# A change to a kernel

A Trainium2 kernel in Tile. Each change is traced through the code before it is run; then its result is given, and at the end why.

## The inputs

From the reference program:

~~~python
D_MODEL = 2048
BATCH = 1
SEQ = 512
DEPTH = 1
DEC_BATCH = 8
DEC_SEQ = 1
PAST_LEN = 4096
PAGE_SIZE = 128
HEAD_DIM = 64
D_MIX = D_MODEL
D_ATTN = D_MIX // 2
D_CONV = D_MIX - D_ATTN
N_HEADS = D_ATTN // HEAD_DIM
CONV_GROUPS = D_CONV // HEAD_DIM
CONV_WIDTH = 3
D_FF = 4 * D_MODEL
DILATED_CONFIGS = ((128, 1), (512, 4), (2048, 16))
ATTN_WINDOW = max(w for w, _ in DILATED_CONFIGS)
N_BUCKETS = 32
MAX_DISTANCE = 2048
Q_BLOCK = 128
EPS = 1e-6
ATTN_SCALE = HEAD_DIM ** -0.5
D_IN = 3 * D_ATTN + 3 * D_CONV
kernel_name = "hymba_dilated_swa_shortconv_decoder_step"
_drawn_inputs = setup_inputs
def setup_inputs(seed: int = 0) -> dict:
    key = jax.random.key(seed)
    ks = jax.random.split(key, 17)
    wb = min(ATTN_WINDOW, PAST_LEN)
    f32 = jnp.float32
    def nrm(k, shape, scale=1.0):
        return jax.random.normal(k, shape, f32) * scale
    return {
        "x_prompt": nrm(ks[0], (BATCH, SEQ, D_MODEL)),
        "x_sample": nrm(ks[1], (DEC_BATCH, DEC_SEQ, D_MODEL)),
        "state_attn_k": nrm(ks[2], (DEPTH, DEC_BATCH, wb, N_HEADS, HEAD_DIM)),
        "state_attn_v": nrm(ks[3], (DEPTH, DEC_BATCH, wb, N_HEADS, HEAD_DIM)),
        "state_conv": nrm(ks[4], (DEPTH, DEC_BATCH, CONV_WIDTH - 1, D_CONV)),
        "rel_bias": nrm(ks[5], (N_BUCKETS, N_HEADS), 0.5),
        "norm_mix": 1.0 + nrm(ks[6], (DEPTH, D_MODEL), 0.05),
        "w_in": nrm(ks[7], (DEPTH, D_MODEL, D_IN), D_MODEL ** -0.5),
        "q_norm": 1.0 + nrm(ks[8], (DEPTH, HEAD_DIM), 0.05),
        "k_norm": 1.0 + nrm(ks[9], (DEPTH, HEAD_DIM), 0.05),
        "conv_w": nrm(ks[10], (DEPTH, CONV_WIDTH, D_CONV), CONV_WIDTH ** -0.5),
        "attn_out_norm": 1.0 + nrm(ks[11], (DEPTH, D_ATTN), 0.05),
        "conv_out_norm": 1.0 + nrm(ks[12], (DEPTH, D_CONV), 0.05),
        "w_out": nrm(ks[13], (DEPTH, D_MIX, D_MODEL), D_MIX ** -0.5),
        "norm_mlp": 1.0 + nrm(ks[14], (DEPTH, D_MODEL), 0.05),
        "w_up": nrm(ks[15], (DEPTH, D_MODEL, D_FF), D_MODEL ** -0.5),
        "w_down": nrm(ks[16], (DEPTH, D_FF, D_MODEL), 0.8 * D_FF ** -0.5),
    }
def setup_inputs(seed=0):
    import zlib
    import numpy as np
    out = dict(_drawn_inputs(seed))
    spreads = {}
    factors = {}
    for name, (base, spread) in spreads.items():
        noise = np.random.default_rng([zlib.crc32(name.encode()), seed]).standard_normal(out[name].shape)
        drawn = base * np.exp(spread * noise) if base else spread * noise
        out[name] = __import__('jax').numpy.asarray(drawn.astype(out[name].dtype))
    for name, factor in factors.items():
        out[name] = (out[name] * factor).astype(out[name].dtype)
    return out
~~~

## The kernel

This version passes the check below. Parts that the changes do not touch are left out, as marked.

~~~python
import math
from collections import deque
from functools import partial
from itertools import chain
from contextlib import ExitStack
import numpy as np
import concourse.bass as bass
import concourse.tile as tile
from concourse import mybir
from concourse._compat import with_exitstack
import concourse._compat as _compat
def _warn_once_fixed(msg, *args, **kwargs):
    kwargs.pop("level", None)
    pass
_compat.warn_once_per_call_stack = _warn_once_fixed
_compat.log.warn_once_per_call_stack = _warn_once_fixed
try:
    import concourse.bass as _b
    _b.log.warn_once_per_call_stack = _warn_once_fixed
except Exception:
    pass
F32 = mybir.dt.float32
F32R = mybir.dt.float32r
AF = mybir.ActivationFunctionType
OP = mybir.AluOpType
AX = mybir.AxisListType
D = 2048
SEQ = 512
NB = 8
TOK = SEQ + NB
HT = TOK // 2
H = 16
E = 64
DA = H * E
FF = 8192
WB = 2048
KT = D // 128
EPS = 1e-6
NEG = -1e30
N_BUCKETS = 32
CONFIGS = ((128, 1), (512, 4), (2048, 16))
LN_EXP_SET = 6
# ... lines 43 to 45 left out
GROUPS = ((1920, 1, 128), (1536, 4, 96), (0, 16, 96))
NP = (128, 97, 96)
GOFF = (0, 128, 225)
NKEY = 321
def _buckets(dist):
    n_exact = N_BUCKETS // 2
    dist = np.asarray(dist)
    large = n_exact + (np.log(np.maximum(dist, 1) / n_exact) / np.log(2048 / n_exact)
                       * (N_BUCKETS - n_exact)).astype(np.int32)
    large = np.minimum(large, N_BUCKETS - 1)
    return np.where(dist < n_exact, dist, large).astype(np.int32)
def _count(d):
    return sum(1 for w, s in CONFIGS if d >= 0 and d <= w and d % s == 0)
def _dist_constants(dists):
    oh = np.zeros((N_BUCKETS, len(dists)), np.float32)
    lc = np.full((len(dists),), NEG, np.float32)
    bk = _buckets(np.maximum(dists, 0))
    for i, d in enumerate(dists):
        n = _count(d)
        if n:
            oh[bk[i], i] = 1.0
            lc[i] = math.log(n)
    return oh, lc
@with_exitstack
def hymba_kernel(ctx, tc, xT, wi, wo, wu, wd, state_k, state_v, sconv, relb, relrep, ohp, lcp, ohd, lcd,
                 gains, qkg, convw, yT, okT, ovT, ocp, oks, ovs, ocs):
    nc = tc.nc
    V, S, P, T, SP = nc.vector, nc.scalar, nc.gpsimd, nc.tensor, nc.sync
    cst = ctx.enter_context(tc.tile_pool(name="cst", bufs=1))
    sl = ctx.enter_context(tc.tile_pool(name="sl", bufs=3))
    wk = ctx.enter_context(tc.tile_pool(name="wk", bufs=1))
    dr = ctx.enter_context(tc.tile_pool(name="dr", bufs=1, space=bass.MemoryType.DRAM))
    p1 = ctx.enter_context(tc.tile_pool(name="p1", bufs=2, space=bass.MemoryType.PSUM))
    p2_scope = ExitStack()
    p2 = p2_scope.enter_context(tc.tile_pool(name="p2", bufs=2, space=bass.MemoryType.PSUM))
    ctx.enter_context(tc.manual_schedule())
    S.add_instruction(mybir.InstLoadActFuncSet(name=nc.get_next_instruction_name(),
                                               act_func_set_id=LN_EXP_SET, ins=[], outs=[]))
    def wt(shape=(128, 2, HT), name="w"):
        return wk.tile(list(shape), F32, name=name, tag="w", bufs=16)
    def gt(shape, name="g"):
        return wk.tile(list(shape), F32, name=name, tag="g", bufs=4)
    def flat(t):
        return t.rearrange("p a b -> p (a b)")
    R0 = cst.tile([128, 2, 8, 2, HT], F32R, name="R0")
    R1 = cst.tile([128, 2, 8, 2, HT], F32R, name="R1")
    R2 = cst.tile([128, 2, 8, 2, HT], F32R, name="R2", tag="R2")
    R3 = cst.tile([128, 8, 2, HT], F32, name="R3", tag="R3")
    R0f, R1f, R2f = (r.rearrange("p a b c d -> p (a b c d)") for r in (R0, R1, R2))
    stream = []
    stream += [wi[0, 0], wi[8, 0], wi[0, 1], wi[8, 1]]
# ... lines 97 to 100 left out
    NS = len(stream)
    raws, his, los = {}, {}, {}
    pos = [0]
    LA = 2
    CL = (WB - 1) * DA // 16
    CC = CL // 23
    copies = [(src, dst, b, i) for b in range(NB) for src, dst in ((state_k, oks), (state_v, ovs)) for i in range(23)]
    copies = deque(copies)
    def copy_chunk():
        if copies:
            src, dst, b, i = copies.popleft()
            a = bass.AP(tensor=src.tensor, offset=src.offset + (b * WB + 1) * DA + i * CC, ap=[[CL, 16], [1, CC]])
            o = bass.AP(tensor=dst.tensor, offset=dst.offset + b * WB * DA + i * CC, ap=[[CL, 16], [1, CC]])
            SP.dma_start(o, a)
    def load(i):
        if i < NS and i not in raws:
            raws[i] = sl.tile([128, 8, 128], F32, name="raw", bufs=3)
            SP.dma_start(raws[i], stream[i])
    def split_part(i, h):
        S.activation(his[i][:, h], raws[i][:, h], AF.Copy)
        V.tensor_tensor(los[i][:, h], raws[i][:, h], his[i][:, h].bitcast(F32), OP.subtract)
    def split(i):
        if i < NS and i not in his:
            load(i)
            his[i] = sl.tile([128, 8, 128], F32R, name="whi")
            los[i] = sl.tile([128, 8, 128], F32R, name="wlo")
            split_part(i, slice(0, 8))
            del raws[i]
    def next_half():
        i = pos[0]
        pos[0] += 1
        split(i)
        split(i + 1)
        load(i + LA + 1)
        if i >= 12 and not 46 <= i < 96:
            copy_chunk()
            if i % 5 == 0:
                copy_chunk()
        return his.pop(i), los.pop(i)
    bg, bgn = deque(), deque()
    done = {"scores": 0}
    def advance(q):
        while q:
            try:
                next(q[0])
                return
            except StopIteration:
                q.popleft()
    def step():
        for e in bgn:
            e[0] -= 1
        if bgn and bgn[0][0] < 0 and done["scores"] >= bgn[0][1]:
            try:
                next(bgn[0][2])
            except StopIteration:
                bgn.popleft()
        advance(bg)
    def drain():
        while bg or bgn:
            step()
    def wait(n):
        for _ in range(n):
            yield
    def mm():
        return p1.tile([128, 2, 512], F32, name="mm", bufs=2)
    def wtile():
        return p2.tile([128, 512], F32, name="pw", bufs=3)
    def stile():
        return p2.tile([128, 512], F32, name="pS", bufs=1)
    def block(ps, wh, wl, k, xh, xl, start, stop, bgs=True):
        for n, (a, b) in enumerate(((wh, xh), (wh, xl), (wl, xh))):
            for t in range(2):
                T.matmul(ps[t][:, :HT] if isinstance(ps, tuple) else ps[:, t, :HT], a[:, k, :], b[:, t, :],
                         start=start and n == 0, stop=stop and n == 2)
                if bgs and (n, t) in ((1, 0), (2, 1)):
                    step()
        if bgs and k == 3:
            split(pos[0] + 1)
    g_all = cst.tile([128, 3, KT], F32, name="g_all")
    S.dma_start(g_all, gains)
    xt = {}
    def load_x(k):
        xt[k] = wt(name="xt")
        SP.dma_start(xt[k], xT[:, k])
    load_x(0)
    for i in range(2):
        raws[i] = sl.tile([128, 8, 128], F32, name="raw", bufs=3)
    for h in range(2):
        for i in range(2):
            SP.dma_start(raws[i][:, 4 * h:4 * h + 4], stream[i][:, 4 * h:4 * h + 4])
        load_x(1 + 2 * h)
        load_x(2 + 2 * h)
    load_x(5)
    load(2)
    load_x(6)
    load_x(7)
    qkgt = cst.tile([128, 2], F32, name="qkgt")
    relt = cst.tile([32, H], F32, name="relt")
    cwt = cst.tile([128, 3, 8], F32, name="cwt")
    sct = cst.tile([128, 8, 2, NB], F32, name="sct")
    ident = cst.tile([128, 128], F32, name="ident")
    P.memset(ident, 1.0)
    P.affine_select(ident, ident, pattern=[[-1, 128]], compare_op=OP.is_equal, fill=0.0, base=0,
                    channel_multiplier=1)
    bd = cst.tile([128, 128], F32R, name="bd")
    V.memset(bd.bitcast(F32), 0.0)
    V.memset(bd[0:64, 0:64].bitcast(F32), 1.0 / E)
    V.memset(bd[64:128, 64:128].bitcast(F32), 1.0 / E)
    ones_d = cst.tile([128, 128], F32, name="ones_d")
    V.memset(ones_d, 1.0 / D)
    ones_a = cst.tile([128, 128], F32, name="ones_a")
    V.memset(ones_a, 1.0 / DA)
    sel = cst.tile([128, 256], F32R, name="sel")
    V.memset(sel.bitcast(F32), 0.0)
    V.memset(sel[:, 127:128].bitcast(F32), 1.0)
    epst = cst.tile([128, 1], F32, name="epst")
    V.memset(epst, EPS)
    def rsqrt(out, st, tmp):
        S.activation(tmp, st, AF.Ln, bias=epst)
        S.activation(tmp, tmp, AF.Exp, scale=-0.5)
        V.scalar_tensor_tensor(out, st, EPS, tmp, op0=OP.add, op1=OP.mult)
        V.scalar_tensor_tensor(out, out, -0.5, tmp, op0=OP.mult, op1=OP.mult)
        V.scalar_tensor_tensor(out, out, 1.5, tmp, op0=OP.add, op1=OP.mult)
    def rstd_gen(out, accs, ones, lead=0):
        yield from wait(lead)
        for t in range(2):
            st = wtile()
            for i, acc in enumerate(accs):
                T.matmul(st[:, :HT], ones, acc[:, t, :], start=i == 0, stop=i == len(accs) - 1)
            tmp = wk.tile([128, HT], F32, name="h", bufs=4)
            rsqrt(out[:, t, :], st[:, :HT], tmp)
            yield
    def split_act(hi, lo, src, g):
        S.activation(hi, src, AF.Copy, scale=g)
        V.scalar_tensor_tensor(lo, src, g, hi.bitcast(F32), op0=OP.mult, op1=OP.subtract)
    def xg(k):
        r = R0 if k < 8 else R1
        return r[:, 0, k % 8], r[:, 1, k % 8]
    accs = [wt(name="acc") for _ in range(2)]
    ps0 = [mm(), mm()]
    def x_tile(k):
        if k + 8 < KT:
            load_x(k + 8)
        x = xt.pop(k)
        hi, lo = xg(k)
        split_act(hi, lo, x, g_all[:, 0, k:k + 1])
        acc = accs[k % 2]
        sq = acc if k < 2 else wt(name="sq")
        if k < 2:
            P.tensor_tensor(sq, x, x, OP.mult)
        else:
            S.activation(sq, x, AF.Square)
            V.tensor_tensor(acc, acc, sq, OP.add)
    rstd = wt(name="rstd")
    for i in range(2):
        his[i] = sl.tile([128, 8, 128], F32R, name="whi")
        los[i] = sl.tile([128, 8, 128], F32R, name="wlo")
    his[3], los[3] = (R2f[:, i * 1024:(i + 1) * 1024].rearrange("p (k n) -> p k n", k=8) for i in range(2))
    x_tile(0)
    for i in range(2):
        split_part(i, slice(0, 4))
    x_tile(1)
    for k in range(KT):
        if k + 2 < KT:
            x_tile(k + 2)
        if k == 0:
            for i in range(2):
                split_part(i, slice(4, 8))
                del raws[i]
            load(3)
        elif k == 3:
            split(2)
            load(4)
            for t_, src in ((qkgt, qkg), (relt, relb), (cwt, convw), (sct, sconv)):
                SP.dma_start(t_, src)
        elif k == 5:
            split_part(3, slice(0, 8))
            del raws[3]
            load(5)
        elif k == 9:
            split(4)
        if k == 15:
            for _ in rstd_gen(rstd, accs, ones_d):
                pass
        hi, lo = xg(k)
        for i in range(2):
            wi_ = i + (2 if k >= 8 else 0)
            block(ps0[i], his[wi_], los[wi_], k % 8, hi, lo, k == 0, k == KT - 1, bgs=False)
    for i in range(4):
        del his[i], los[i]
    pos[0] = 4
    V.tensor_scalar(qkgt[:, 0:1], qkgt[:, 0:1], E ** -0.5, None, op0=OP.mult)
    scr_rr = dr.tile([H, 640], F32, name="scr_rr")
    scr_T = dr.tile([128, 8, 2, 512], F32, name="scr_T")
    scr_qkv = dr.tile([NB, 3, DA], F32, name="scr_qkv")
    in_scr = set()
    def toeplitz(j):
        in_scr.add(j)
        SP.dma_start(scr_T[:, j].rearrange("p h c -> h p c"),
                     bass.AP(tensor=scr_rr.tensor, offset=scr_rr.offset + 2 * j * 640 + 127,
                             ap=[[640, 2], [-1, 128], [1, 512]]))
    def load_T(j):
        assert j in in_scr
        TB[j] = gt([128, 2, 512], name="T")
        SP.dma_start(TB[j], scr_T[:, j])
    def bias_gen():
        oh = gt([32, 640], name="oh")
        SP.dma_start(oh, ohp)
        lc = gt([H, 640], name="lc")
        SP.dma_start(lc, lcp)
        yield
        rr = gt([H, 640], name="rr")
        for t in range(2):
            st = wtile()
            T.matmul(st[:H, :320], relt, oh[:, t * 320:(t + 1) * 320], start=True, stop=True)
            V.tensor_tensor(rr[:, t * 320:(t + 1) * 320], st[:H, :320], lc[:, t * 320:(t + 1) * 320], OP.add)
            yield
        SP.dma_start(scr_rr, rr)
        yield from wait(8)
        toeplitz(0)
        toeplitz(1)
    bg.append(bias_gen())
    qh, ql, kh, kl = (R2f[:, i * TOK:(i + 1) * TOK] for i in range(4))
    pth = R2f[:, 2080:2080 + 2048].rearrange("p (s t) -> p s t", s=4)
    ptl = R2f[:, 4128:4128 + 2048].rearrange("p (s t) -> p s t", s=4)
    vh = R2f[:, 6176:6176 + 512].rearrange("p (s f) -> p s f", s=4)
    vl = R2f[:, 6688:6688 + 512].rearrange("p (s f) -> p s f", s=4)
    RAW, TB = {}, {}
    def norm_gen(j, raw, sq, gain, hi, lo, k_out):
        for t in range(2):
            st = wtile()
            for i in range(2):
                T.matmul(st[:, :HT], bd, sq[i][:, t, :], start=i == 0, stop=i == 1)
            yield from wait(3)
            r0 = wk.tile([128, HT], F32, name="h", bufs=4)
            S.activation(r0, st[:, :HT], AF.Ln, bias=epst)
            S.activation(r0, r0, AF.Exp, scale=-0.5)
            t1 = wk.tile([128, HT], F32, name="h", bufs=4)
            V.scalar_tensor_tensor(t1, st[:, :HT], EPS, r0, op0=OP.add, op1=OP.mult)
            V.scalar_tensor_tensor(raw[:, t, :], raw[:, t, :], gain, r0, op0=OP.mult, op1=OP.mult)
            V.scalar_tensor_tensor(t1, t1, -0.5, r0, op0=OP.mult, op1=OP.mult)
            V.scalar_tensor_tensor(raw[:, t, :], t1, 1.5, raw[:, t, :], op0=OP.add, op1=OP.mult)
            yield from wait(3)
        S.activation(hi, flat(raw), AF.Copy)
        V.tensor_tensor(lo, flat(raw), hi.bitcast(F32), OP.subtract)
        if k_out is not None:
            SP.dma_start(k_out, flat(raw)[:, :SEQ])
        done["norm", j] = done.get(("norm", j), 0) + 1
    def attn_gen(j):
        while done.get(("norm", j)) != 2:
            yield
        if j not in TB:
            load_T(j)
        yield from wait(1 if j else 10)
        st = wtile()
        for i in range(3):
            T.transpose(st[:NB, i * 128:(i + 1) * 128], flat(RAW[i, j])[:, SEQ:], ident)
        yield from wait(3)
        stg = wt((NB, 3, 128), name="stg")
        S.activation(stg.rearrange("p a b -> p (a b)"), st[:NB, :384], AF.Copy)
        SP.dma_start(scr_qkv[:, :, j * 128:(j + 1) * 128], stg)
        st = wtile()
        for s in range(4):
            T.transpose(st[:, s * 128:(s + 1) * 128], flat(RAW[2, j])[:, s * 128:(s + 1) * 128], ident)
        yield from wait(3)
        sv = st.rearrange("p (s f) -> p s f", s=4)
        S.activation(vh, sv, AF.Copy)
        V.tensor_tensor(vl, sv, vh.bitcast(F32), OP.subtract)
        yield
        pt = {}
        def score(hp, tb):
            w = (tb + 1) * 128
            r = slice(hp * E, (hp + 1) * E)
            q = slice(tb * 128, (tb + 1) * 128)
            s = stile()
            for n, (a, b) in enumerate(((qh, kh), (qh, kl), (ql, kh))):
                T.matmul(s[:, :w], a[r, q], b[r, :w], start=n == 0, stop=n == 2)
            lg = wt((128, 512), name="lg")
            sm = wk.tile([128, 4], F32, name="sm", bufs=8)
            V.tensor_tensor_reduce(out=lg[:, :w], in0=s[:, :w], in1=TB[j][:, hp, 512 - w:], scale=1.0, scalar=-3e38,
                                   op0=OP.add, op1=OP.max, accum_out=sm[:, 0:1])
            V.tensor_scalar(sm[:, 1:2], sm[:, 0:1], -1.0, None, op0=OP.mult)
            S.activation(lg[:, :w], lg[:, :w], AF.Exp, bias=sm[:, 1:2], accum_out=sm[:, 2:3])
            pt[hp, tb] = lg, sm
        def norm_p(hp, tb):
            w = (tb + 1) * 128
            lg, sm = pt[hp, tb]
            V.reciprocal(sm[:, 3:4], sm[:, 2:3])
            V.tensor_scalar(lg[:, :w], lg[:, :w], sm[:, 3:4], None, op0=OP.mult)
        def trans(hp, tb):
            lg, sm = pt.pop((hp, tb))
            st = wtile()
            for s in range(tb + 1):
                T.transpose(st[:, s * 128:(s + 1) * 128], lg[:, s * 128:(s + 1) * 128], ident)
            sv = st.rearrange("p (s t) -> p s t", s=4)[:, :tb + 1]
            q = slice(tb * 128, (tb + 1) * 128)
            S.activation(pth[:, :tb + 1, q], sv, AF.Copy)
            V.tensor_tensor(ptl[:, :tb + 1, q], sv, pth[:, :tb + 1, q].bitcast(F32), OP.subtract)
        def pv(hp):
            st = wtile()
            for s in range(4):
                for n, (a, b) in enumerate(((vh, pth), (vh, ptl), (vl, pth))):
                    T.matmul(st[:, s * 128:], a[:, s, :], b[:, s, s * 128:], start=s == 0 and n == 0,
                             stop=s == 3 and n == 2, skip_group_check=True)
                yield
            r = slice(hp * E, (hp + 1) * E)
            S.activation(flat(R3[:, j])[r, :SEQ], st[r, :], AF.Copy)
            yield
        seq = [(hp, tb) for hp in range(2) for tb in range(4)]
        for n in range(len(seq) + 3):
            if n < len(seq):
                score(*seq[n])
            if 1 <= n <= len(seq):
                norm_p(*seq[n - 1])
            if n == len(seq) - 1:
                done["scores"] = j + 1
            yield from wait(3)
            if n == 7:
                yield from wait(3)
                if j < 6:
                    toeplitz(j + 2)
                yield from pv(0)
            if n >= 3:
                trans(*seq[n - 3])
            yield from wait(3)
        yield from wait(5)
        yield from pv(1)
    def ev_qkv(t, j, ps):
        raw = wt(name="raw")
        RAW[t, j] = raw
        if isinstance(ps, tuple):
            for h in range(2):
                V.tensor_tensor(raw[:, h], ps[h][:, :HT], rstd[:, h], OP.mult)
        else:
            V.tensor_tensor(raw, ps[:, :, :HT], rstd, OP.mult)
        if t == 1 and j:
            load_T(j)
        if t < 2:
            sh, sl_ = (wk.tile([128, 2, HT], F32R, name="sq", tag=g_, bufs=n_) for g_, n_ in (("w", 16), ("g", 4)))
            S.activation(sh, raw, AF.Square)
            sq = wt(name="tmp")
            P.tensor_tensor(sq, raw, raw, OP.mult)
            P.tensor_tensor(sl_, sq, sh.bitcast(F32), OP.subtract)
            hi, lo = (qh, ql) if t == 0 else (kh, kl)
            bgn.append([24 if j else 30, j, norm_gen(j, raw, (sh, sl_), qkgt[:, t:t + 1], hi, lo, okT[:, j] if t else None)])
        else:
            SP.dma_start(ovT[:, j], flat(raw)[:, :SEQ])
            bg.append(attn_gen(j))
    def proj(ev, ps=None):
        ps = ps or mm()
        for h in range(2):
            wh, wl = next_half()
            for k in range(8):
                hi, lo = xg(8 * h + k)
                block(ps, wh, wl, k, hi, lo, h == 0 and k == 0, h == 1 and k == 7)
        ev(ps)
    ev_qkv(0, 0, ps0[0])
    ev_qkv(1, 0, ps0[1])
    for j in range(8):
        for t in range(3):
            if j or t == 2:
                proj(lambda ps: ev_qkv(t, j, ps), None if j else (stile(), wtile()))
    def dec_gen():
        yield from wait(20)
        new_k, new_v = scr_qkv[:, 1], scr_qkv[:, 2]
        for src, dst in ((new_k, oks), (new_v, ovs)):
            SP.dma_start(bass.AP(tensor=dst.tensor, offset=dst.offset + (WB - 1) * DA, ap=[[WB * DA, NB], [1, DA]]), src)
        tiles = {}
        def load_q(b):
            for i in range(2):
                tiles["q", b, i] = wt((128, 8, E), name="qb")
                SP.dma_start(tiles["q", b, i].rearrange("p h e -> p (h e)"),
                             bass.AP(tensor=scr_qkv.tensor, offset=scr_qkv.offset + b * 3 * DA + i * 512,
                                     ap=[[0, 128], [1, 512]]))
        def load_kv(src, new, kind, b, g):
            r0, dr_, n = GROUPS[g]
            t = gt([128, H, E], name="kv")
            tiles[kind, b, g] = t
            f = t.rearrange("p h e -> p (h e)")
            SP.dma_start(f[:n], bass.AP(tensor=src.tensor, offset=src.offset + (b * WB + r0) * DA,
                                        ap=[[dr_ * DA, n], [1, DA]]))
            if g == 1:
                SP.dma_start(f[96:97], new[b:b + 1])
        sc = wt((128, 3, 128), name="sc")
        items = [(b, g) for b in range(NB) for g in range(3)]
        def pre(n):
            if n < len(items):
                b, g = items[n]
                if g == 0:
                    load_q(b)
                load_kv(state_k, new_k, "k", b, g)
        pre(0)
        pre(1)
        yield from wait(12)
        for n in range(len(items) + 1):
            if n < len(items):
                b, g = items[n]
                t = tiles["k", b, g]
# ... lines 499 to 502 left out
            if n:
                b, g = items[n - 1]
                t = tiles.pop(("k", b, g))
                V.tensor_reduce(sc[:NP[g], g, b * H:(b + 1) * H], t[:NP[g]], axis=AX.X, op=OP.add)
            pre(n + 2)
            yield from wait(3)
        yield from wait(6)
        st = wtile()
        for g in range(3):
            T.transpose(st[:, GOFF[g]:GOFF[g] + NP[g]], sc[:NP[g], g, :], ident[:NP[g], :NP[g]])
        oh = gt([32, NKEY], name="oh")
        SP.dma_start(oh, ohd)
        lc = wt((128, NKEY), name="lc")
        SP.dma_start(lc, lcd)
        rp = wt((32, 128), name="rp")
        SP.dma_start(rp, relrep)
        yield from wait(12)
        sb = stile()
        T.matmul(sb[:, :NKEY], rp, oh, start=True, stop=True)
        yield from wait(2)
        V.tensor_tensor(lc, sb[:, :NKEY], lc, OP.add)
        sm = wk.tile([128, 4], F32, name="sm", bufs=8)
        lg = wt((128, NKEY), name="lg")
        V.tensor_tensor_reduce(out=lg, in0=st[:, :NKEY], in1=lc, scale=1.0, scalar=-3e38,
                               op0=OP.add, op1=OP.max, accum_out=sm[:, 0:1])
        V.tensor_scalar(sm[:, 1:2], sm[:, 0:1], -1.0, None, op0=OP.mult)
        S.activation(lg, lg, AF.Exp, bias=sm[:, 1:2], accum_out=sm[:, 2:3])
        yield from wait(2)
        yield from wait(2)
        V.reciprocal(sm[:, 3:4], sm[:, 2:3])
        V.tensor_scalar(lg, lg, sm[:, 3:4], None, op0=OP.mult)
        yield from wait(2)
        yield from wait(2)
        st = wtile()
        for g in range(3):
            T.transpose(st[:NP[g], g * 128:(g + 1) * 128], lg[:, GOFF[g]:GOFF[g] + NP[g]], ident)
        pT = wt((128, 3, 128), name="pT")
        yield from wait(2)
        for g in range(3):
            S.activation(pT[:NP[g], g, :], st[:NP[g], g * 128:(g + 1) * 128], AF.Copy)
        loaded = set()
        def prev(n):
            if n < len(items) and n not in loaded:
                loaded.add(n)
                load_kv(state_v, new_v, "v", *items[n])
        od = [wtile(), wtile()]
        prev(0)
        prev(1)
        yield from wait(12)
        for n in range(len(items) + 1):
            if n < len(items):
                b, g = items[n]
                t = tiles["v", b, g]
# ... lines 556 to 558 left out
            if n and items[n - 1][1]:
                b, g = items[n - 1]
                a = tiles["v", b, 0]
                V.tensor_tensor(a[:NP[g]], a[:NP[g]], tiles.pop(("v", b, g))[:NP[g]], OP.add)
                if g == 2:
                    a = tiles.pop(("v", b, 0)).rearrange("p h e -> p (h e)")
                    parts = []
                    for i in range(2):
                        ah, al = (wk.tile([128, 512], F32R, name="ah", tag="w", bufs=16) for _ in range(2))
                        S.activation(ah, a[:, i * 512:(i + 1) * 512], AF.Copy)
                        V.tensor_tensor(al, a[:, i * 512:(i + 1) * 512], ah.bitcast(F32), OP.subtract)
                        parts += [ah, al]
                    prev(n + 2)
                    yield from wait(13)
                    for m, t in enumerate(parts):
                        T.matmul(od[m // 2], sel[:, 127 - b:255 - b], t, start=b == 0 and m % 2 == 0,
                                 stop=b == NB - 1 and m % 2 == 1)
            prev(n + 2)
            yield from wait(3)
        os = [wt((NB, 512), name="os") for _ in range(2)]
        for i in range(2):
            S.activation(os[i], od[i][:NB], AF.Copy)
        yield from wait(4)
        st = wtile()
        for f in range(8):
            T.transpose(st[:, f * NB:(f + 1) * NB], os[f // 4][:, f % 4 * 128:f % 4 * 128 + 128], ident[:NB, :NB])
        yield from wait(2)
        S.activation(R3.rearrange("p k a b -> p k (a b)")[:, :, SEQ:],
                     st[:, :64].rearrange("p (f b) -> p f b", f=8), AF.Copy)
    cp_o = cst.tile([128, 8, 2], F32, name="cp_o")
    cs_o = cst.tile([128, 8, 2, NB], F32, name="cs_o")
    CV = {}
    def ev_conv(t, j, ps):
        if t == 0:
            CV["v"] = wt(name="vc")
            V.tensor_tensor(CV["v"], ps[:, :, :HT], rstd, OP.mult)
        elif t == 1:
            gc = wt(name="gc")
            V.tensor_tensor(gc, ps[:, :, :HT], rstd, OP.mult)
            up = wt((128, TOK + 2), name="up")
            P.memset(up[:, 0:2], 0.0)
            V.tensor_tensor(up[:, 2:], flat(gc), flat(CV.pop("v")), OP.mult)
            y = wt(name="y")
            yf = flat(y)
            V.tensor_scalar(yf, up[:, 2:], cwt[:, 2, j:j + 1], None, op0=OP.mult)
            for i in (1, 0):
                V.scalar_tensor_tensor(yf[:, :SEQ], up[:, i:i + SEQ], cwt[:, i, j:j + 1], yf[:, :SEQ],
                                       op0=OP.mult, op1=OP.add)
                V.scalar_tensor_tensor(yf[:, SEQ:], sct[:, j, i, :], cwt[:, i, j:j + 1], yf[:, SEQ:],
                                       op0=OP.mult, op1=OP.add)
            P.tensor_copy(cp_o[:, j, :], up[:, SEQ:SEQ + 2])
            P.tensor_copy(cs_o[:, j, 0, :], sct[:, j, 1, :])
            P.tensor_copy(cs_o[:, j, 1, :], up[:, SEQ + 2:])
            CV["y"] = y
        else:
# ... lines 614 to 620 left out
            else:
                sq = wt(name="sq")
                S.activation(sq, c, AF.Square)
                V.tensor_tensor(CV["acc"], CV["acc"], sq, OP.add)
    bg.append(dec_gen())
    for j in range(8):
        for t in range(3):
# ... lines 628 to 630 left out
    S.dma_start(ocs, cs_o)
    X1 = {k: (gt([128, 2, 2, HT], name="x1") if k % 2 == 0 else None) for k in range(8)}
    def x1(k):
        return X1[k - k % 2][:, k % 2] if k < 8 else R3[:, k - 8]
    rstd_c = wt(name="rstd_c")
    rstd_a = wt(name="rstd_a")
    def o_gen():
        acc = wt(name="acc_a")
        for k in range(8):
            sq = wt(name="sq") if k else acc
            S.activation(sq, R3[:, k], AF.Square)
            if k:
                V.tensor_tensor(acc, acc, sq, OP.add)
            yield from wait(4)
        yield from rstd_gen(rstd_a, [acc], ones_a, 8)
        for k in range(8):
            V.tensor_tensor(R3[:, k], R3[:, k], rstd_a, OP.mult)
            split_act(R0[:, 0, k], R0[:, 1, k], R3[:, k], g_all[:, 1, k:k + 1])
            yield from wait(14)
    bg.append(rstd_gen(rstd_c, [CV["acc"]], ones_a, 11))
    bg.append(o_gen())
    for o in range(16):
        xr = wt(name="xr")
# ... lines 654 to 660 left out
        if o == 15:
            drain()
        V.tensor_tensor(x1(o), tmp, xr, OP.add)
    OPS = ("B11", "T1", "T2", "B21", "T3", "B22", "T4")
    scr_x1 = dr.tile([128, KT, 2, HT], F32, name="scr_x1")
    scr_a = dr.tile([128, 8, 7, 4, HT], F32, name="scr_a")
    def slot(flat_ap, n, kts):
        size = 2 * kts * HT
        v = flat_ap[:, n * size:(n + 1) * size].rearrange("p (h k n) -> p h k n", h=2, k=kts)
        return v[:, 0], v[:, 1]
    def split2(hi, lo, src, eng=V):
        S.activation(hi, src, AF.Copy)
        eng.tensor_tensor(lo, src, hi.bitcast(F32), OP.subtract)
    XO = {"B11": slot(R1f, 0, 8), "T1": slot(R1f, 1, 8), "T2": slot(R2f, 0, 8), "B21": slot(R2f, 1, 8),
# ... lines 675 to 682 left out
    NG = len(groups)
    Q = {}
    def q_load(gi, o, h):
        if gi >= NG:
            return
        src = groups[gi][3][o, h]
        if o == 0:
            t = sl.tile([128, 8, 128], F32, name="raw", bufs=3)
# ... lines 691 to 700 left out
    def pieces(*qs):
        if any(isinstance(q, list) for q in qs):
            for i in range(2):
                yield tuple(q[i] if isinstance(q, list) else q[:, 4 * i:4 * i + 4] for q in qs)
        else:
            yield qs
    def on_vector(gi, i):
        if gi < 31:
            return gi >= 4
        return i in {31: (1, 3), 32: (3,)}.get(gi, (1, 2, 3, 4))
    def q_sum(gi, i):
        out, a, b, op = SUMS[i]
        if gi < NG:
            e = V if on_vector(gi, i) else P
            for o_, a_, b_ in pieces(Q[gi, *out], Q[gi, *a], Q[gi, *b]):
                e.tensor_tensor(o_, a_, b_, op)
    SUMS = {1: ((1, 0), (1, 0), (1, 1), OP.add),
# ... lines 718 to 720 left out
    AQ = ((0, 0), (1, 0), (0, 0), (0, 1), (1, 0), (0, 0), (1, 1))
    WHL = {}
    def q_split_gen(n, halves=False):
# ... lines 724 to 726 left out
        hi = sl.tile([128, 8, 128], F32R, name="whi")
        lo = sl.tile([128, 8, 128], F32R, name="wlo")
# ... lines 729 to 740 left out
    def q_split(n):
        next(q_split_gen(n), None)
# ... lines 743 to 760 left out
    def pair_a(i):
        xa = x1(i)
        V.tensor_tensor(xa[:, 1], xa[:, 1], xa[:, 0], OP.subtract)
        yield
        split2(XO["B11"][0][:, i], XO["B11"][1][:, i], xa[:, 0])
        yield
        split2(XO["T1"][0][:, i], XO["T1"][1][:, i], xa[:, 1])
        yield
    def pair_b(i):
        xa, xb = x1(i), x1(i + 8)
        V.tensor_tensor(xa[:, 1], xb[:, 1], xa[:, 1], OP.subtract)
        yield
        split2(XO["T2"][0][:, i], XO["T2"][1][:, i], xa[:, 1])
        yield
        split2(XO["B21"][0][:, i], XO["B21"][1][:, i], xb[:, 0])
        V.tensor_tensor(xa[:, 0], xa[:, 1], xa[:, 0], OP.subtract)
        V.tensor_tensor(xa[:, 1], xb[:, 0], xa[:, 1], OP.subtract)
        yield
    def square_gen(n, x1t):
        sq = wt(name="sq") if n else acc2
        S.activation(sq, x1t, AF.Square)
        if n:
            P.tensor_tensor(acc2, acc2, sq, OP.add)
        yield
    def out_done(n, o, ps):
        late = q_split_gen(2, True) if n == 15 else iter(())
# ... lines 787 to 790 left out
        S.activation(x1(o), x1t, AF.Copy, scale=g_all[:, 2, o:o + 1])
        next(late, None)
        bg.append(chain(wait(2), pair_b(o - 8) if n % 2 else pair_a(o)))
        if n >= 14:
            drain()
        if n == 15:
            bg.append(late_gen())
            bg.append(chain(wait(24), square_gen(n, x1t)))
        else:
            next(square_gen(n, x1t), None)
# ... lines 801 to 820 left out
    p3 = ctx.enter_context(tc.tile_pool(name="p3", bufs=2, space=bass.MemoryType.PSUM))
    def late_gen():
# ... lines 823 to 829 left out
        t4 = cst.tile([128, 2, 8, HT], F32R, name="T4x", tag="R3")
# ... lines 831 to 836 left out
    RA = {}
    KEPT = ("B11", "B21", "T3", "B22")
    def a_load(c, names=OPS):
        RA.setdefault(c, {})
        if c and "B11" in names:
            t = cst.tile([128, 4, 4, HT], F32, name="ra", tag="R3")
            RA[c].update({name: [(0, 4, t[:, i])] for i, name in enumerate(KEPT)})
        for name in names:
            if name not in RA[c]:
                RA[c][name] = [(k, k + 2, wt((128, 2, HT), name="ra")) for k in (0, 2)]
            for k0, k1, v in RA[c][name]:
                SP.dma_start(v, scr_a[:, c, OPS.index(name), k0:k1])
    def put(c, name, src):
        s_ = free_slots.popleft()
        DO[c, name] = s_
        for k0, k1, v in src:
            if isinstance(s_, list):
                for i in range(2):
                    v_ = v if k1 - k0 == 2 else v[:, 2 * i:2 * i + 2]
                    if k0 <= 2 * i < k1:
                        split2(s_[0][i], s_[1][i], v_)
            else:
                split2(s_[0][:, k0:k1], s_[1][:, k0:k1], v)
    def op_gen(c):
        for i, name in enumerate(OPS):
            put(c, name, RA[c].pop(name))
            if c == 0:
                a_load(c, OPS[i + 3:i + 4])
            yield
    def op_view(s_):
        if isinstance(s_, list):
            return tuple((lambda kt, h=h: s_[h][kt // 2][:, kt % 2, :]) for h in range(2))
        return tuple((lambda kt, h=h: s_[h][:, kt, :]) for h in range(2))
    def product(n, ps, x, kts):
        wh, wl = WHL.pop(n)
        for k in range(8):
            r, kt = divmod(k, kts)
            for m, (a, b) in enumerate(((wh, x[0]), (wh, x[1]), (wl, x[0]))):
                T.matmul(ps[:, r, :HT], a[:, k, :], b(kt),
                         start=n % 7 in ((0, 1, 3) if kts == 8 else (0, 1)) and kt == 0 and m == 0,
                         stop=kt == kts - 1 and m == 2, skip_group_check=True)
                if m:
                    step()
    FIRST = 3
    rstd2, rstd2sq = wt(name="rstd2"), wt(name="rstd2sq")
    relu, todo, A12 = deque(), deque(), {}
    def out_a(k, names, src):
        i = [OPS.index(name) for name in names]
        SP.dma_start(scr_a[:, k // 8, i[0]:i[-1] + 1:max(1, i[-1] - i[0]), k % 4], src)
    def square_out(t, k, n, late=False):
        if late:
            V.tensor_tensor(t, t, rstd2sq, OP.mult)
# ... lines 889 to 903 left out
    def sum_t1(a, k):
        V.tensor_tensor(a[:, 0], a[:, 1], a[:, 0], OP.subtract)
        out_a(k, ("T1",), a[:, 0:1])
    def sum_t2(t2, a, b):
        V.tensor_tensor(t2[:, 0], b[:, 1], a[:, 0], OP.subtract)
    def sum_t3(a, b, k):
        V.tensor_tensor(a[:, 1], b[:, 1], a[:, 1], OP.subtract)
        out_a(k, ("T3",), a[:, 1:2])
    def sum_t4(t2, b, k):
        V.tensor_tensor(t2[:, 1], b[:, 0], t2[:, 0], OP.subtract)
        out_a(k, ("T2", "T4"), t2)
# ... lines 915 to 917 left out
    ACCT = (3, 10, 17, 24)
    LOADS = ((0, 3), (0, 6), (1, 2), (1, 5), (2, 1), (2, 4), (3, 0))
    for n in range(7 * NG):
        gi, pi = divmod(n, 7)
        kind, c, g, _ = groups[gi]
        if pi == 0:
            pa, pb = (p1, p3) if gi % 2 == 0 else (p3, p1)
            nm = {p1: "mm", p3: "mn"}
            A_ = pa.tile([128, 2, 512], F32, name=nm[pa], bufs=2)
            if kind == "up":
                cs = [wt(name="cs") for _ in range(2)]
        elif pi == 1:
            D_ = pb.tile([128, 2, 512], F32, name=nm[pb], bufs=2)
        elif pi == 3 and kind == "up":
            C_ = pa.tile([128, 2, 512], F32, name=nm[pa], bufs=2)
# ... lines 933 to 937 left out
        if kind == "up":
# ... lines 939 to 966 left out
            if gi == 2 and pi == 4:
                st = p3.tile([128, 2, 512], F32, name="mn", bufs=2)
                for t in range(2):
                    T.matmul(st[:, t, :HT], ones_d, acc2[:, t, :], start=True, stop=True)
                for t in range(2):
                    rsqrt(rstd2[:, t], st[:, t, :HT], wk.tile([128, HT], F32, name="h", bufs=4))
                V.tensor_tensor(rstd2sq, rstd2, rstd2, OP.mult)
        else:
# ... lines 975 to 977 left out
            if pi == 0:
                C_ = pa.tile([128, 2, 512], F32, name=nm[pa], bufs=2)
# ... lines 980 to 991 left out
        if n == 31 * 7 + 3:
            acc = cst.tile([128, KT, 2, HT], F32, name="yacc", tag="R2")
# ... lines 994 to 996 left out
        for _ in range(2):
# ... lines 998 to 1007 left out
        elif kind == "down":
            if g == 3:
                free_slots.append(DO.pop((c, OPS[pi])))
            if c == 0 and (g, pi) in ((0, 0), (1, 0)):
                free_slots.append([[wk.tile([128, 2, HT], F32R, name="wo", tag="w", bufs=16)
# ... lines 1013 to 1026 left out
def kernel(x_prompt, x_sample, state_attn_k, state_attn_v, state_conv, rel_bias,
# ... lines 1028 to 1033 left out
    A = lambda a: np.asarray(a)
    C = np.ascontiguousarray
    def cols(v):
        return A(v).reshape(-1, 128).T
# ... lines 1038 to 1041 left out
    ins = {
# ... lines 1043 to 1051 left out
        "relrep": np.tile(rel, (1, NB)),
        "ohp": oh_p,
        "lcp": np.tile(lc_p, (H, 1)),
        "ohd": oh_d,
        "lcd": np.tile(lc_d, (128, 1)),
        "gains": np.stack([cols(norm_mix), np.concatenate([cols(attn_out_norm), cols(conv_out_norm)], 1),
                           cols(norm_mlp)], 1),
        "qkg": np.stack([np.tile(A(q_norm).reshape(E), 2), np.tile(A(k_norm).reshape(E), 2)], 1),
# ... lines 1060 to 1072 left out
    for name, a in ins.items():
        a = C(a)
        arrays[name] = a
        args.append(nc.dram_tensor(name, a.shape, _mybir.dt.from_np(a.dtype), kind="ExternalInput").ap())
    for name, shape in outs.items():
        args.append(nc.dram_tensor(name, shape, _mybir.dt.float32, kind="ExternalOutput").ap())
# ... lines 1079 to 1088 left out
~~~

## The check

Each version is built for the chip and then run in the instruction-level simulator with its race detector on. The run must end, and the outputs must be finite and agree with the reference within bounds. A version can fail by a data race, a semaphore race, a deadlock, NaN or inf, wrong values, a read of memory that it has not written, or a refusal by the build. The simulator fills memory that was never written with NaN and refuses most reads of bytes that still belong to an earlier tile. Tile gives a tile its slot at its first write; tiles of one tag take their slots in the order in which the code first writes them, while other ready work may be reordered; a deadlock over slots is found when the kernel is built.

## Change 1, to the kernel above

~~~diff
--- before.py
+++ after.py
@@ -164,9 +164,9 @@
     def mm():
         return p1.tile([128, 2, 512], F32, name="mm", bufs=2)
     def wtile():
-        return p2.tile([128, 512], F32, name="pw", bufs=3)
+        return p2.tile([128, 512], F32, name="pw", bufs=2)
     def stile():
-        return p2.tile([128, 512], F32, name="pS", bufs=1)
+        return p2.tile([128, 512], F32, name="pS", bufs=2)
     def block(ps, wh, wl, k, xh, xl, start, stop, bgs=True):
         for n, (a, b) in enumerate(((wh, xh), (wh, xl), (wl, xh))):
             for t in range(2):
@@ -323,8 +323,7 @@
     qh, ql, kh, kl = (R2f[:, i * TOK:(i + 1) * TOK] for i in range(4))
     pth = R2f[:, 2080:2080 + 2048].rearrange("p (s t) -> p s t", s=4)
     ptl = R2f[:, 4128:4128 + 2048].rearrange("p (s t) -> p s t", s=4)
-    vh = R2f[:, 6176:6176 + 512].rearrange("p (s f) -> p s f", s=4)
-    vl = R2f[:, 6688:6688 + 512].rearrange("p (s f) -> p s f", s=4)
+    vv = R2f[:, 6176:6176 + 1024].rearrange("p (h s c e) -> p h s c e", h=2, s=4, c=2)
     RAW, TB = {}, {}
     def norm_gen(j, raw, sq, gain, hi, lo, k_out):
         for t in range(2):
@@ -363,18 +362,22 @@
         for s in range(4):
             T.transpose(st[:, s * 128:(s + 1) * 128], flat(RAW[2, j])[:, s * 128:(s + 1) * 128], ident)
         yield from wait(3)
-        sv = st.rearrange("p (s f) -> p s f", s=4)
-        S.activation(vh, sv, AF.Copy)
-        V.tensor_tensor(vl, sv, vh.bitcast(F32), OP.subtract)
+        sv = st.rearrange("p (s h e) -> p h s e", s=4, h=2)
+        S.activation(vv[:, :, :, 0], sv, AF.Copy)
+        V.tensor_tensor(vv[:, :, :, 1], sv, vv[:, :, :, 0].bitcast(F32), OP.subtract)
         yield
         pt = {}
-        def score(hp, tb):
+        def products(tb):
             w = (tb + 1) * 128
-            r = slice(hp * E, (hp + 1) * E)
             q = slice(tb * 128, (tb + 1) * 128)
-            s = stile()
+            ss = [stile() for _ in range(2)]
             for n, (a, b) in enumerate(((qh, kh), (qh, kl), (ql, kh))):
-                T.matmul(s[:, :w], a[r, q], b[r, :w], start=n == 0, stop=n == 2)
+                for hp in range(2):
+                    r = slice(hp * E, (hp + 1) * E)
+                    T.matmul(ss[hp][:, :w], a[r, q], b[r, :w], start=n == 0, stop=n == 2)
+            return ss
+        def score(hp, tb, s):
+            w = (tb + 1) * 128
             lg = wt((128, 512), name="lg")
             sm = wk.tile([128, 4], F32, name="sm", bufs=8)
             V.tensor_tensor_reduce(out=lg[:, :w], in0=s[:, :w], in1=TB[j][:, hp, 512 - w:], scale=1.0, scalar=-3e38,
@@ -399,31 +402,37 @@
         def pv(hp):
             st = wtile()
             for s in range(4):
-                for n, (a, b) in enumerate(((vh, pth), (vh, ptl), (vl, pth))):
-                    T.matmul(st[:, s * 128:], a[:, s, :], b[:, s, s * 128:], start=s == 0 and n == 0,
-                             stop=s == 3 and n == 2, skip_group_check=True)
+                for n, b in enumerate((pth, ptl)):
+                    T.matmul(st[:, s * 128:], vv[:, hp, s].rearrange("p c e -> p (c e)"), b[:, s, s * 128:],
+                             start=s == 0 and n == 0, stop=s == 3 and n == 1, skip_group_check=True)
                 yield
             r = slice(hp * E, (hp + 1) * E)
-            S.activation(flat(R3[:, j])[r, :SEQ], st[r, :], AF.Copy)
+            o = flat(R3[:, j])[r, :SEQ]
+            S.activation(o, st[:E, :], AF.Copy)
+            V.tensor_tensor(o, st[E:, :], o, OP.add)
             yield
-        seq = [(hp, tb) for hp in range(2) for tb in range(4)]
-        for n in range(len(seq) + 3):
-            if n < len(seq):
-                score(*seq[n])
-            if 1 <= n <= len(seq):
-                norm_p(*seq[n - 1])
-            if n == len(seq) - 1:
+        for tb in range(4):
+            ss = products(tb)
+            for hp in range(2):
+                score(hp, tb, ss[hp])
+            yield from wait(4)
+            if tb == 3:
                 done["scores"] = j + 1
+            for hp in range(2):
+                norm_p(hp, tb)
+            yield from wait(4)
+            if tb:
+                trans(0, tb - 1)
             yield from wait(3)
-            if n == 7:
-                yield from wait(3)
-                if j < 6:
-                    toeplitz(j + 2)
-                yield from pv(0)
-            if n >= 3:
-                trans(*seq[n - 3])
-            yield from wait(3)
+        if j < 6:
+            toeplitz(j + 2)
+        trans(0, 3)
         yield from wait(5)
+        yield from pv(0)
+        for tb in range(4):
+            trans(1, tb)
+            yield from wait(4)
+        yield from wait(2)
         yield from pv(1)
     def ev_qkv(t, j, ps):
         raw = wt(name="raw")
~~~

### Trace

1. The diff, in order.
   - `wtile` tag "pw" goes from 3 to 2 slots, and `stile` tag "pS" from 1 to 2.
   - `vh`, `vl` become one view `vv` at `R2f[6176:7200]`.
   - The V split writes `vv[:, :, :, 0]` and `vv[:, :, :, 1]`.
   - `products(tb)` fills two pS tiles, and `score` takes the tile as an argument.
   - `pv` uses 128-column weights and two products, then two evacuation instructions.
   - The loop order becomes both heads per `tb`, with head 1 transposed after `pv(0)`.

2. PSUM space. `mm` is [128, 2, 512] fp32, two banks, times 2 slots: 4 banks. pw 2 plus pS 2 makes 4. The total is 8 of 8, as before.

3. Do two pw slots suffice while the first V projection holds `(stile(), wtile())`? That projection writes `ps[1]` in its first block and holds one pw slot for 32 steps. `bias_gen` writes its two `st` at steps 2 and 3, and each is read by the `V.tensor_tensor` right after its matmuls, so they share the other slot in turn. `norm_gen` for q starts once its count of 30 is below zero, at step 31, long after `bias_gen` has used its tiles. Two are live, never three. `rstd_gen` ran before, one tile at a time, each read by `rsqrt`.

4. Steady state for pw. `step` advances only the head of `bgn` and the head of `bg`. A norm holds one `st` across `wait(3)`. The attention generator holds at most one: the QKV transposes are evacuated before the V transposes start, `trans` writes and reads within one call, and `pv` holds one over four yields. One plus one is two. No third request is queued ahead of a release.

5. `dec_gen` holds `od = [wtile(), wtile()]`, both slots, for all of b = 0..7. Does anybody ask for pw meanwhile? The norms of j = 7 are over, since `attn_gen(7)` waits for both and `dec_gen` stands behind it in `bg`. `rstd_gen(rstd_c, ...)` and `o_gen` stand behind `dec_gen`. Inside it, the earlier `st` tiles are read before `od` is first written, and `os` copies both `od` tiles before the next `st`. The printed part of `ev_conv` takes no pw tile; its left-out lines cannot be judged.

6. pS. `products` writes `ss[0]` and `ss[1]` alternately, three matmuls each; both `score` calls read them at once. The next `products` reuses the slots after the `tensor_tensor_reduce` reads, which come earlier in DVE order and depend only on earlier work. `dec_gen` takes one `sb`. The two heads use rows 0-63 and 64-127, different row tiles. The Trainium skill's PSUM page forbids different row tiles in the same bank at once; here each head has its own tile and so its own bank, and `start` in one bank clears no bits in the other. That hazard is absent.

7. `vv` layout. 1024 = 2·4·2·64, strides h 512, s 128, c 64, e 1; the end 7200 is below 8320, the width of `R2f`, and `ptl` ends at 6176. The source `(s h e)` has s stride 128, h stride 64, and feature h·64+e is head h of the pair, as `r` in `products` has it. Both operands are [128, 2, 4, 64], three free dims, within the 3-D patterns of tensor_tensor. The DVE op reads one PSUM and one SBUF input. All 1024 elements are written before `pv`.

8. `pv` by hand. Weights `vv[:, hp, s]` are 128 contiguous columns: 64 hi then 64 lo. Output rows 0-63 gather hi·(pth+ptl), rows 64-127 lo·(pth+ptl). Their sum is the old three products plus lo·lo, which only adds precision. The first matmul, s = 0, n = 0, covers all 512 columns and all four quadrants with `start`; s = 3 ends with n = 1, the last of two. `b[:, s, s*128:]` for s = 3 reads query block 3 only, and `trans` wrote blocks s ≤ tb. Nothing unwritten is read.

9. Evacuation. For hp = 0, ACT copies `st[:64]` to R3 rows 0-63, then DVE adds `st[64:]` and `o` into `o`. For hp = 1, ACT moves partitions 0-63 to 64-127 and DVE stays on 64-127. Does the shifted pair break the quadrant rule? The skill's VectorE page concerns two SBUF inputs starting in different quadrants; here one is PSUM, one SBUF, so no A instruction arises. Start partitions 0 and 64 suit both. The add reads `o` after ACT writes it, a dependency across engines that Tile tracks, which also keeps ACT and DVE apart on the bank. In-place `o` is element for element.

10. Loop order, first trips. tb = 0: products, two scores, norms, no transpose. tb = 1: the same, then `trans(0, 0)`. tb = 3 ends with `trans(0, 2)`, and after the loop `trans(0, 3)`; `pv(0)` follows, with blocks 0..3 complete. Then `trans(1, 0..3)` overwrite `pth`, `ptl` after `pv(0)` has read them, a WAR that Tile orders, and `pv(1)` follows. Each `norm_p` precedes its `trans`. `done["scores"]` is set after `products(3)`, so the next norm writes qh/kh later in code than their last read.

11. Slots of tag "w", 16. At tb = 3 the live `lg` are (0,2), (0,3), (1,0..3): six. Add `rstd`, the next raw q, k, v and two `sh`: 12, plus a passing `tmp` and `stg`: 14. Lag must not pile up another set: an attention takes about 8+44+5+5+16+2+5 = 85 steps against 96 per j, and the old loop about 92. For j = 0 scores end near step 111, norm q of 1 starts there, and attention 1 starts near 151; the delay then shrinks. With conv tiles after j = 7 (vc, gc, up, y) the sum stays lower.

12. Tag "g", 4 slots. Around `ev_qkv(1, 1)`: TB[0], `sl_` of q, TB[1], `sl_` of k, exactly 4. Around `ev_qkv(1, 2)`, step 192: TB[1], `sl_`, TB[2], `sl_` again 4; scores of 1 end near 196. `toeplitz(j + 2)` runs about step 122 of j, ahead of `load_T(j + 2)` at about 224, so the assert holds. `sm` has 8 slots with at most 4 live. No printed use of `vh`, `vl` or `seq` survives.

13. Weighing. No fault has been found. The riskiest new access is the partition-shifted evacuation with `V.tensor_tensor(o, st[E:, :], o, OP.add)`; it closes on `o` being its only SBUF input and on the ACT write just before it. Next is pw at two slots, closed by the serial `bg` queue. The forecast is a pass.

Verdict before the run: it passes the check (chance of passing: 86 in 100).

### Result

The version deadlocked.

~~~text
DeadlockException: Deadlock detected!
Tile rr_502 (needed by I-505, InstTensorTensor from kernel.py::316) is waiting for a slot of tag 'g' of pool 'wk' (bufs=4); all of that tag's slots are held by lc_497, oh_495, sq_471, sq_479.
Tile pw_509 (needed by I-510, InstMatmult from kernel.py::315) is waiting for a slot of tag 'pw' (without tag= or offset=, a tile's tag is its name) of pool 'p2' (bufs=2); all of that tag's slots are held by pw_485, pw_503.
If the tiles on a line above must be live at the same time, raise bufs= for their tag or give some of them another tag.
  line 1088, in kernel: with _tile.TileContext(nc) as tc:
~~~

## Trying a fix

The first wait is `rr`, which needs a "g" slot. All four are held: `oh`, `lc` and the two `sl_` tiles `sq_471` and `sq_479` of `ev_qkv`. Each `sl_` goes free only after its norm's second-half matmuls, at a later step; `oh` and `lc` go free only after the adds into `rr`. So I-505 cannot read `pw_503`. The first V projection holds `pw_485`, and the second bias tile `pw_509` finds no slot. Cutting "pw" from 3 to 2 set this off: the third slot had held that tile while `rr` waited, and trace step 3 took each bias tile to be read at once. The repair must let `rr` be written without waiting for a norm. Raising "pw" would need a ninth bank. Two 320-column halves fit tag "w" without enlarging its slots, and few of its 16 are live here.

~~~diff
--- before.py
+++ after.py
@@ -310,11 +310,11 @@
         SP.dma_start(lc, lcp)
         yield
-        rr = gt([H, 640], name="rr")
         for t in range(2):
+            rr = wt((H, 320), name="rr")
             st = wtile()
             T.matmul(st[:H, :320], relt, oh[:, t * 320:(t + 1) * 320], start=True, stop=True)
-            V.tensor_tensor(rr[:, t * 320:(t + 1) * 320], st[:H, :320], lc[:, t * 320:(t + 1) * 320], OP.add)
+            V.tensor_tensor(rr, st[:H, :320], lc[:, t * 320:(t + 1) * 320], OP.add)
+            SP.dma_start(scr_rr[:, t * 320:(t + 1) * 320], rr)
             yield
-        SP.dma_start(scr_rr, rr)
         yield from wait(8)
         toeplitz(0)
~~~

Each bias tile is now read at once, so both pass through the pw slot beside the V projection before the norms start at step 31, and `oh` and `lc` leave "g". Tag "w" gains two short-lived tiles while about five are live, and 1280 bytes fit its slots. `toeplitz` now depends on two stores into `scr_rr`, tracked as the eight into `scr_qkv` are. A later slot shortage in left-out lines, or a refusal of the partition-shifted evacuation, could still show. Chance of passing: 80 in 100.

The patched version passed the check.

The run confirms that the build no longer deadlocks and that the outputs pass; the patched version was not run on a chip. The patch cures the fault for the check and keeps the change whole, "pw" at 2 included. It gives up one store of `rr` for two, and borrows "w" slots briefly.

The cause says that `oh` and `lc` "go free only after the adds into `rr`". That holds for `lc`; `oh` is last read by the second bias matmul.

## Why change 1 failed

The deciding rule is in the message: a tile waits until its tag has a free slot. The earliest "g" slot that could come free was that of `oh`, after the second bias matmul. That matmul needed a "pw" slot, the first bias tile kept its own until the add, and the add waited for `rr`: a cycle. The projection's tile likely stays because its later matmuls stand behind the blocked one in the TensorE order.

Before the change the second matmul took the third slot, `oh` was released and `rr` got its slot.

On a chip. The build stops while the instructions are being ordered, so no program exists and nothing reaches a chip.

The trace in hindsight. Step 3 failed. It said that each `st` of `bias_gen` "is read by the `V.tensor_tensor` right after its matmuls, so they share the other slot in turn". It assumed that the read can always run, without asking whether its output `rr` has a slot.

Step 12 counted tag "g" only around `ev_qkv(1, 1)` and `ev_qkv(1, 2)`, never at j = 0. The printed code gives the count there: two `sl_` tiles from the calls `ev_qkv(0, 0, ps0[0])` and `ev_qkv(1, 0, ps0[1])`, then `oh`, `lc` and `rr`, five for `bufs=4`. Step 3 itself placed the norms at step 31, so neither `sl_` could go by step 3. Only `oh` could, and that needs two `st` tiles live beside the projection's.

Step 3's "Two are live, never three" is therefore false, and so is the closing of pw in step 13 on the serial `bg` queue. In the patched version `rr` takes no "g" slot, and the sharing that step 3 described holds.

Step 12 also misplaces `load_T(j + 2)` at about 224: for j = 0 it runs in `ev_qkv(1, 2)`, at step 192 as the same step says. That is still after `toeplitz(2)` near 122, so the assert holds.

To carry over. When a tag loses a slot, check for each tile of it whether the instruction that frees it writes a tile of another full tag, and which instruction frees that one. Count both tags together at the start-up phase, not only in the steady loop.
